# A change to a kernel

A Trainium2 kernel in raw Bass. Each change is traced through the code before it is run; then its result is given, and at the end why.

## The inputs

From the reference program:

~~~python
D_MODEL = 1024
BATCH = 1
SEQ = 256
DEPTH = 1
DEC_BATCH = 8
DEC_SEQ = 1
PAST_LEN = 2048
PAGE_SIZE = 128
D_MIX = D_MODEL
D_GMLP = D_MIX // 2
D_LRU = D_MIX - D_GMLP
GMLP_GROUPS = 4
GMLP_GROUP_DIM = D_GMLP // GMLP_GROUPS
CHUNK = 128
LRU_HEADS = 8
LRU_HEAD_DIM = D_LRU // LRU_HEADS
CONV_W = 4
LRU_C = 8.0
N_EXPERTS = 32
TOP_K = 4
D_FF_EXPERT = D_MODEL
SWIGLU_LIMIT = 7.0
SWIGLU_ALPHA = 1.702
PLE_DIM = 256
EPS = 1e-6
D_IN = 2 * D_GMLP + 2 * D_LRU
kernel_name = "hymba_gmlp_rglru_moe_decode_step"
F32 = jnp.float32
_drawn_inputs = setup_inputs
def setup_inputs(seed: int = 0) -> dict:
    key = jax.random.key(seed)
    ks = iter(jax.random.split(key, 40))
    nrm = lambda shape, s=1.0: jax.random.normal(next(ks), shape, F32) * s
    gain = lambda shape: 1.0 + nrm(shape, 0.05)
    u = jax.random.uniform(next(ks), (DEPTH, D_LRU), F32, 0.9, 0.999)
    s_root = u ** (1.0 / LRU_C)
    lam = jnp.log(s_root) - jnp.log1p(-s_root)
    return {
        "x_prompt": nrm((BATCH, SEQ, D_MODEL)),
        "x_sample": nrm((DEC_BATCH, DEC_SEQ, D_MODEL)),
        "state_conv": nrm((DEPTH, DEC_BATCH, CONV_W - 1, D_LRU)),
        "state_lru": nrm((DEPTH, DEC_BATCH, D_LRU), 0.5),
        "p_prompt": nrm((DEPTH, BATCH, SEQ, PLE_DIM)),
        "p_sample": nrm((DEPTH, DEC_BATCH, DEC_SEQ, PLE_DIM)),
        "g_mix": gain((DEPTH, D_MODEL)),
        "w_in": nrm((DEPTH, D_MODEL, D_IN), D_MODEL ** -0.5),
        "g_v": gain((DEPTH, D_GMLP)),
        "w_s": nrm((DEPTH, GMLP_GROUPS, CHUNK, CHUNK), 0.5 * CHUNK ** -0.5),
        "b_s": 1.0 + nrm((DEPTH, GMLP_GROUPS, CHUNK), 0.1),
        "conv_w": nrm((DEPTH, CONV_W, D_LRU), CONV_W ** -0.5),
        "conv_b": nrm((DEPTH, D_LRU), 0.01),
        "w_a": nrm((DEPTH, LRU_HEADS, LRU_HEAD_DIM, LRU_HEAD_DIM), LRU_HEAD_DIM ** -0.5),
        "b_a": nrm((DEPTH, LRU_HEADS, LRU_HEAD_DIM), 0.01),
        "w_x": nrm((DEPTH, LRU_HEADS, LRU_HEAD_DIM, LRU_HEAD_DIM), LRU_HEAD_DIM ** -0.5),
        "b_x": nrm((DEPTH, LRU_HEADS, LRU_HEAD_DIM), 0.01),
        "lam": lam,
        "g_oa": gain((DEPTH, D_GMLP)),
        "g_ob": gain((DEPTH, D_LRU)),
        "w_out": nrm((DEPTH, D_MIX, D_MODEL), D_MIX ** -0.5),
        "g_ffn": gain((DEPTH, D_MODEL)),
        "w_r": nrm((DEPTH, D_MODEL, N_EXPERTS), D_MODEL ** -0.5),
        "b_r": nrm((DEPTH, N_EXPERTS), 0.01),
        "w1": nrm((DEPTH, N_EXPERTS, D_MODEL, 2 * D_FF_EXPERT), D_MODEL ** -0.5),
        "b1": nrm((DEPTH, N_EXPERTS, 2 * D_FF_EXPERT), 0.01),
        "w2": nrm((DEPTH, N_EXPERTS, D_FF_EXPERT, D_MODEL), D_FF_EXPERT ** -0.5),
        "b2": nrm((DEPTH, N_EXPERTS, D_MODEL), 0.01),
        "g_ple": gain((DEPTH, D_MODEL)),
        "w_pg": nrm((DEPTH, D_MODEL, D_MODEL), D_MODEL ** -0.5),
        "b_pg": nrm((DEPTH, D_MODEL), 0.01),
        "w_pp": nrm((DEPTH, PLE_DIM, D_MODEL), PLE_DIM ** -0.5),
        "g_final": gain((D_MODEL,)),
    }
def setup_inputs(seed=0):
    import zlib
    import numpy as np
    out = dict(_drawn_inputs(seed))
    spreads = {}
    factors = {'b_a': 21.362,
     'b_x': 5.457,
     'b_r': 2.996,
     'b1': 8.0,
     'b2': 8.0,
     'g_ple': 8.0,
     'b_pg': 64.0}
    for name, (base, spread) in spreads.items():
        noise = np.random.default_rng([zlib.crc32(name.encode()), seed]).standard_normal(out[name].shape)
        drawn = base * np.exp(spread * noise) if base else spread * noise
        out[name] = __import__('jax').numpy.asarray(drawn.astype(out[name].dtype))
    for name, factor in factors.items():
        out[name] = (out[name] * factor).astype(out[name].dtype)
    return out
~~~

## The kernel

This version passes the check below. Parts that the changes do not touch are left out, as marked.

~~~python
from contextlib import ExitStack
import concourse.bass as bass
from concourse import mybir
ALU = mybir.AluOpType
ACT = mybir.ActivationFunctionType
AX = mybir.AxisListType
F32 = mybir.dt.float32
BF16 = mybir.dt.bfloat16
I32 = mybir.dt.int32
P = 128
VECTOR_ROWS = {"g_mix": (0, 8), "g_ffn": (8, 8), "g_ple": (16, 8), "conv_w": (24, 16), "conv_b": (40, 4),
               "lam": (44, 4), "b_a": (48, 4), "b_x": (52, 4), "g_oa": (56, 4), "g_ob": (60, 4)}
N_VECTOR_ROWS = 64
def decode_step(nc, a, out):
    SEQ, D = a["x_prompt"].shape[1:]
    NS = a["x_sample"].shape[0]
    DL = a["state_lru"].shape[2]
    NE, FF2 = a["w1"].shape[1], a["w1"].shape[3]
    FF = FF2 // 2
    PLE = a["w_pp"].shape[1]
    TAPS = a["conv_w"].shape[1]
    HEADS, HD = a["w_a"].shape[1], a["w_a"].shape[2]
    GROUPS = a["w_s"].shape[1]
    EPS = 1e-6
    LRU_C = 8.0
    LIMIT, ALPHA = 7.0, 1.702
    TOP_K = 4
    T = SEQ + NS
    TILES = [(t, P) for t in range(SEQ // P)] + [(SEQ // P, NS)]
    NT = len(TILES)
    KD = D // P
    NB = DL // P
    HALF = 512
    assert D == 2 * HALF and FF == D and SEQ == 2 * P and GROUPS == NB and HD * 2 == P
    CAP = 64
    MAX_ROUNDS = -(-T // CAP)
    STEPS = NE * MAX_ROUNDS
    W1_SLOTS, W2_SLOTS = KD, FF // P // 2
    SLOTS = W1_SLOTS + W2_SLOTS
    PARTS = 3
    with ExitStack() as ctx:
        def sb(name, shape, dt=F32, stack=ctx):
            return stack.enter_context(nc.sbuf_tensor(name, shape, dt))
        def sem(name):
            return ctx.enter_context(nc.semaphore(name))
        bank = [ctx.enter_context(nc.psum_tensor(f"bank{i}", [P, HALF], F32)) for i in range(8)]
        ring = sb("ring", [P, SLOTS, FF2])
        h = sb("h", [P, NT, D])
        hn = sb("hn", [P, NT, D])
        nT = sb("nT", [P, KD, T])
        b1_parts = sb("b1_parts", [P, FF2], BF16)
        ident = sb("ident", [P, P])
# ... lines 53 to 73 left out
        NL = NE + TOP_K
# ... lines 75 to 109 left out
        lamt = sb("lamt", [P, 8, NB], stack=mix)
        wr = sb("wr", [P, KD, NE], stack=mix)
        b2 = sb("b2", [NE, D], stack=mix)
        br = sb("br", [NE, 1], stack=mix)
# ... lines 114 to 119 left out
        wpick = sb("wpick", [P, NT, 2 * CAP], stack=moe)
        wpickT = sb("wpickT", [P, T], stack=moe)
        b1_pick = sb("b1_pick", [P, CAP], BF16, stack=moe)
        xgT = sb("xgT", [P, KD, CAP], stack=moe)
        gmin = sb("gmin", [P, HALF], stack=moe)
        uclip = sb("uclip", [P, HALF], stack=moe)
# ... lines 126 to 141 left out
        b1_rows = hn[0:NE, :, :].rearrange("p t d -> p (t d)")[:, 0:FF2]
        w_in = [ring[:, 2 * g:2 * g + 2, :].rearrange("p s n -> p (s n)").rearrange("p (k n) -> p k n", k=KD)
                for g in range(4)]
        w_out = ring[:, W1_SLOTS:SLOTS, :].rearrange("p s n -> p (s n)").rearrange("p (k n) -> p k n", k=KD)
        w_pg = ring[:, 0:4, :].rearrange("p s n -> p (s n)").rearrange("p (k n) -> p k n", k=KD)
        w_pp = ring[:, 4, :].rearrange("p (k n) -> p k n", k=PLE // P)
        x_in = sem("x_in")
# ... lines 149 to 159 left out
        p_in = sem("p_in")
# ... lines 161 to 245 left out
        spread = sem("spread")
        h_added = sem("h_added")
        p_turned = sem("p_turned")
        pT_ready = sem("pT_ready")
# ... lines 250 to 256 left out
        def vcol(name, k):
            return vecT[:, VECTOR_ROWS[name][0] + k:VECTOR_ROWS[name][0] + k + 1]
        def halves(n):
            return slice(n * HALF, (n + 1) * HALF)
        block = ctx.enter_context(nc.Block())
        @block.sync
        def _(sp):
# ... lines 264 to 269 left out
            def load_slot(j, e):
                if j < W1_SLOTS:
                    src = a["w1"][0][bass.ds(e, 1)][:, j * P:(j + 1) * P, :].rearrange("e p n -> p (e n)")
                    sp.dma_start(ring[:, j, :], src).then_inc(slot_in[j], 16)
                else:
                    m = j - W1_SLOTS
                    src = a["w2"][0][bass.ds(e, 1)][:, 2 * m * P:(2 * m + 2) * P, :].rearrange(
                        "e (q p) n -> p (e q) n", p=P)
                    sp.dma_start(ring[:, j, :].rearrange("p (q n) -> p q n", q=2), src).then_inc(slot_in[j], 16)
            for j in range(SLOTS):
                if j < W1_SLOTS:
# ... lines 281 to 307 left out
            def link(ins):
                pool_count[0] += 1
                ins.then_inc(pool_done, 1)
                pool.wait_ge(pool_done, pool_count[0])
# ... lines 312 to 334 left out
        def _(act):
            count = [0]
            def link(ins):
                count[0] += 1
                ins.then_inc(act_done, 1)
                act.wait_ge(act_done, count[0])
            def load(dst, src, s, single_elements=False):
                act.dma_start(dst, src, allow_slow_non_contiguous=single_elements).then_inc(s, 16)
            for name, (r0, n) in VECTOR_ROWS.items():
                src = a[name][0]
                if name in ("b_a", "b_x"):
                    src = src.rearrange("(r q) j -> r (q j)", q=2)
                elif name == "conv_w":
                    src = src.rearrange("k (r j) -> (k r) j", j=P)
                else:
                    src = src.rearrange("(r j) -> r j", j=P)
                load(vrows[r0:r0 + n, :], src, vec_in)
            load(past[0:3 * NS, :], a["state_conv"][0].rearrange("b k d -> (b k) d"), past_in)
            load(past[3 * NS:3 * NS + NS, :], a["state_lru"][0], past_in)
            act.wait_ge(zeroed, 4)
            for dst, name in ((wab, "w_a"), (wxb, "w_x")):
                src = a[name][0].rearrange("(b q) i j -> q i b j", q=2)
                for q in range(2):
                    load(dst[HD * q:HD * (q + 1), :, HD * q:HD * (q + 1)], src[q], gates_in)
            load(ws[:], a["w_s"][0].rearrange("g t s -> t g s"), ws_in)
            load(gv[:], a["g_v"][0].partition_broadcast(P), gv_in)
# ... lines 361 to 367 left out
            def row_rms(stage, junk_rows):
                for t, rows in TILES:
                    if stage == 1:
                        act.wait_ge(h_mixed, t + 1)
                    link(act.activation(junk_rows[0:rows, :], h[0:rows, t, :], ACT.Square,
                                        accum_out=sumsq[0:rows, t:t + 1]))
                act.activation(rms[:], sumsq[:], ACT.Sqrt, bias=eps_col[:], scale=1.0 / D).then_inc(rms_ready, 1)
            def take_nT(stage, gain):
                for k in range(1, KD, 2):
                    act.wait_ge(hn_turned, stage * KD + k + 1)
                    act.activation(nT[:, k, :], bank[4 + k % 4][:, 0:T], ACT.Identity,
                                   scale=vcol(gain, k)).then_inc(nT_act, 1)
# ... lines 380 to 385 left out
            act.activation(lamt[:, 2, :], lamt[:, 1, :], ACT.Exp, scale=-1.0).then_inc(lam_exp_ready, 1)
            act.wait_ge(hn_turned, KD)
            load(b1_rows, a["b1"][0], b1_in)
            act.wait_ge(turned, 3)
            act.activation(wsT[:].rearrange("p g t -> p (g t)"), bank[2][:], ACT.Copy).then_inc(wsT_ready, 1)
            def take_z(first, count_, body):
                for b in range(first, first + count_):
                    act.wait_ge(z_made, b + 1)
                    body(b % NB, bank[b % 4])
            def to_xpad(blk, z):
                act.activation(xpad[:, blk, 3:3 + SEQ], z[:, 0:SEQ], ACT.Copy).then_inc(z_taken, 1)
                act.activation(xpad[:, blk, 3 + SEQ:].rearrange("p (s k) -> p s k", k=4)[:, :, 3], z[:, SEQ:T],
                               ACT.Copy).then_inc(z_taken, 1)
            def gelu_to(dst):
                def body(blk, z):
                    act.activation(dst[:, blk, :], z[:, 0:T], ACT.Gelu_apprx_tanh).then_inc(z_taken, 2)
                return body
# ... lines 403 to 475 left out
            with act.Fori(0, n) as i:
# ... lines 477 to 480 left out
                act.wait_ge(wpick_turned, i + 1)
                act.activation(wpickT[:], bank[0][:, 0:T], ACT.Copy).then_inc(wpickT_ready, 1)
                act.wait_ge(slots_free, (i + 1) * SLOTS)
                act.activation(y[:], bank[2][:], ACT.Copy).then_inc(y_ready, 1)
# ... lines 485 to 488 left out
            load(gfin[:], a["g_final"].partition_broadcast(P), rows_in)
            act.wait_ge(h_added, (n + 1) * (2 * NT))
            for t, rows in TILES:
                link(act.activation(gate[0:rows, t, :], h[0:rows, t, :], ACT.Square,
# ... lines 493 to 515 left out
        def _(dve):
            count = [0]
            def link(ins):
                count[0] += 1
                ins.then_inc(dve_done, 1)
                dve.wait_ge(dve_done, count[0])
# ... lines 522 to 534 left out
            def norm_rows(stage):
                dve.wait_ge(rms_ready, stage + 1)
                link(dve.reciprocal(rstd[:], rms[:]))
                for t, rows in TILES:
                    dve.tensor_scalar(hn[0:rows, t, :], h[0:rows, t, :], rstd[0:rows, t:t + 1], None, ALU.mult
                                      ).then_inc(hn_ready, 1)
            def take_nT(stage, gain):
                for k in range(0, KD, 2):
                    dve.wait_ge(hn_turned, stage * KD + k + 1)
                    dve.tensor_scalar(nT[:, k, :], bank[4 + k % 4][:, 0:T], vcol(gain, k), None, ALU.mult
                                      ).then_inc(nT_dve, 1)
            norm_rows(0)
# ... lines 547 to 555 left out
            L = [lamt[:, j, :] for j in range(8)]
            lam = vecT[:, VECTOR_ROWS["lam"][0]:VECTOR_ROWS["lam"][0] + NB]
            link(dve.tensor_scalar(L[0], lam, -1.0, None, ALU.mult))
            link(dve.tensor_tensor(L[1], lam, L[0], ALU.max))
            dve.tensor_scalar(L[0], L[0], 0.0, None, ALU.max).then_inc(lam_abs_ready, 1)
            dve.wait_ge(lam_exp_ready, 1)
            link(dve.tensor_scalar(L[3], L[2], 2.0, None, ALU.add))
            link(dve.reciprocal(L[3], L[3]))
            link(dve.tensor_tensor(L[2], L[2], L[3], ALU.mult))
            link(dve.tensor_tensor(L[3], L[2], L[2], ALU.mult))
            link(dve.memset(L[4], 1.0 / 17))
            for odd in range(15, 0, -2):
                link(dve.tensor_tensor(L[4], L[4], L[3], ALU.mult))
                link(dve.tensor_scalar(L[4], L[4], 1.0 / odd, None, ALU.add))
            link(dve.tensor_tensor(L[4], L[4], L[2], ALU.mult))
            link(dve.scalar_tensor_tensor(out=L[5], in0=L[4], scalar=2.0, in1=L[0], op0=ALU.mult, op1=ALU.add))
            link(dve.tensor_scalar(L[6], L[5], LRU_C, None, ALU.mult))
            dve.tensor_scalar(L[7], L[5], -LRU_C, None, ALU.mult).then_inc(decay_ready, 1)
            for blk in range(NB):
                dve.wait_ge(z_taken, 2 * (blk + 1))
# ... lines 576 to 590 left out
            dve.wait_ge(lru_act, NB)
            link(dve.tensor_scalar(conv[:, :, 0:T], th[:], 1.0, None, ALU.add))
            link(dve.reciprocal(conv[:, :, 0:T], conv[:, :, 0:T]))
            dve.scalar_tensor_tensor(out=th[:], in0=th[:], scalar=2.0, in1=conv[:, :, 0:T],
# ... lines 595 to 635 left out
            for g in range(GROUPS):
                dve.tensor_scalar(w00_diag[0:NS, g, :], ident[0:NS, 0:NS], w00[0:NS, g:g + 1], None, ALU.mult)
            dve.tensor_scalar(bs_rows[:, SEQ:T], ones[0:GROUPS, 0:NS], bs_rows[:, 0:1], None, ALU.mult
                              ).then_inc(bs_ready, 1)
            for blk in range(NB):
# ... lines 641 to 677 left out
            for t in range(NT):
                link(dve.max(top[:, t, :], lg[:, t, :]))
            dve.tensor_scalar(negmax[:], top[:, :, TOP_K], -1.0, None, ALU.mult).then_inc(negmax_ready, 1)
            for t in range(NT):
                link(dve.match_replace(left[:, t, :], top[:, t, :], lg[:, t, :], -3.0e38))
            link(dve.tensor_tensor(picked[:], left[:, :, 0:NE], lg[:, :, 0:NE], ALU.is_lt))
            dve.tensor_copy(picked_b[:], picked[:]).then_inc(picked_ready, 1)
            dve.wait_ge(ex_ready, NT)
            link(dve.tensor_tensor(cw[:], ex[:], picked[:], ALU.mult))
            link(dve.tensor_reduce(exsum[:], cw[:], AX.X, ALU.add))
            link(dve.reciprocal(exsum[:], exsum[:]))
            for t in range(NT):
                ins = dve.tensor_scalar(cw[:, t, :], cw[:, t, :], exsum[:, t:t + 1], None, ALU.mult)
            ins.then_inc(cw_ready, 1)
            dve.wait_ge(places_made, 1)
            dve.tensor_copy(slot1[:, 0:2, :], bank[2][:, 0:2 * NE].rearrange("p (t e) -> p t e", t=2))
            link(dve.tensor_copy(slot1[0:NS, 2, :], bank[2][0:NS, 2 * NE:3 * NE]))
            for rows, tt in ((P, slice(0, 2)), (NS, slice(2, 3))):
                link(dve.scalar_tensor_tensor(out=slot1[0:rows, tt, :], in0=slot1[0:rows, tt, :], scalar=1.0,
                                              in1=picked[0:rows, tt, :], op0=ALU.add, op1=ALU.mult))
            for r in range(MAX_ROUNDS):
                cols = slice(r * NE, (r + 1) * NE)
                shift = -1.0 - CAP * r
                dve.tensor_scalar(pos[:, 0:2, cols], slot1[:, 0:2, :], shift, None, ALU.add)
                for q in range(PARTS):
                    dve.tensor_scalar(pos[32 * q:32 * q + NS, 2, cols], slot1[0:NS, 2, :], shift, None, ALU.add)
                dve.tensor_copy(share[:, 0:2, cols], cw[:, 0:2, :])
                dve.tensor_copy(share[0:NS, 2, cols], cw[0:NS, 2, :])
                for q in range(PARTS):
                    dve.tensor_copy(expert_pick[NE * q:NE * (q + 1), cols], ident[0:NE, 0:NE])
            link(dve.memset(expert_pick[0:PARTS * NE, STEPS:STEPS + 1], 0.0))
            link(dve.tensor_reduce(rounds[:, 0:1], bank[3][:, 0:NE], AX.X, ALU.max))
            for r in range(1, MAX_ROUNDS):
                dve.memset(rounds[:, r:r + 1], float(CAP * r))
            link(dve.memset(rounds[:, 6:7], 0.0))
            link(dve.tensor_scalar(rounds[:, 1:MAX_ROUNDS], rounds[:, 1:MAX_ROUNDS], rounds[:, 0:1], None, ALU.is_lt))
            link(dve.tensor_reduce(rounds[:, 6:7], rounds[:, 1:MAX_ROUNDS], AX.X, ALU.add))
            dve.tensor_scalar(n_steps[:, 0:1], rounds[:, 6:7], float(NE), float(NE), ALU.mult, ALU.add)
            dve.tensor_scalar(n_steps[:, 1:2], rounds[:, 6:7], float(NE), None, ALU.mult).then_inc(steps_ready, 1)
            for t, rows in TILES:
                dve.wait_ge(b2_made, t + 1)
                for m in range(2):
                    src = bank[4 + 2 * t + m] if t < 2 else bank[m]
                    ins = dve.tensor_tensor(h[0:rows, t, halves(m)], src[0:rows, :], h[0:rows, t, halves(m)], ALU.add)
                ins.then_inc(b2_added, 1)
            dve.wait_ge(stored, 16 * 6)
            dve.wait_ge(steps_ready, 1)
            dve.memset(xs_parts[:], 0.0).then_inc(moe_zeroed, 1)
            dve.memset(y[:], 0.0).then_inc(y_ready, 1)
            dve.memset(wpickT[:], 0.0).then_inc(wpickT_ready, 1)
            def make_pick(step):
                for t, rows in ((0, P), (1, P), (2, PARTS * 32)):
                    ins = dve.tensor_scalar(pick[0:rows, t, :], slot_no[0:rows, 0:CAP],
                                            pos[0:rows, t, bass.ds(step, 1)], None, ALU.is_equal)
                ins.then_inc(pick_ready, 1)
            def make_b1_pick(step):
                dve.tensor_scalar(b1_pick[0:PARTS * NE, :], ones_b[0:PARTS * NE, 0:CAP],
                                  expert_pick[0:PARTS * NE, bass.ds(step, 1)], None, ALU.mult
                                  ).then_inc(b1_pick_ready, 1)
            def make_xgT(step):
                dve.wait_ge(gathered, step + 1)
                dve.tensor_tensor(xgT[:], bank[3][:].rearrange("p (k s) -> p k s", k=KD),
                                  g_ffn_wide, ALU.mult).then_inc(xgT_ready, 1)
            g0 = VECTOR_ROWS["g_ffn"][0]
            g_ffn_wide = vecT[:, g0:g0 + KD].unsqueeze(2).to_broadcast([P, KD, CAP])
            make_pick(0)
            make_b1_pick(0)
            dve.wait_ge(parts_r, NT)
            dve.wait_ge(parts_h, 2 * NT)
            dve.tensor_tensor(xs_parts[64:64 + NS, :], hn[0:NS, 2, :], xs_mid[:], ALU.subtract
                              ).then_inc(xs_low_ready, 1)
            make_xgT(0)
            def add_tile(t, rows, products, added):
                dve.wait_ge(spread, products)
                dve.wait_ge(h_added, added)
                for m in range(2):
                    src = bank[4 + 2 * (t % 2) + m]
                    dve.tensor_tensor(h[0:rows, t, halves(m)], src[0:rows, :], h[0:rows, t, halves(m)], ALU.add
                                      ).then_inc(h_added, 1)
            n = dve.value_load(n_steps[0:1, 0:1], min_val=NE, max_val=STEPS)
            with dve.Fori(0, n) as i:
                dve.wait_ge(gathered, i + 1)
                make_pick(i + 1)
                dve.wait_ge(wpick_turned, i)
                for t, rows in TILES:
                    ins = dve.tensor_scalar(wpick[0:rows, t, :], slot_no[0:rows, :],
                                            pos[0:rows, t, bass.ds(i, 1)], share[0:rows, t, bass.ds(i, 1)],
                                            ALU.is_equal, ALU.mult)
                ins.then_inc(wpick_ready, 1)
                dve.wait_ge(gate_made, i + 1)
                dve.wait_ge(sig_ready, i)
                dve.tensor_scalar(gmin[:], bank[0][:], LIMIT, None, ALU.min).then_inc(gmin_ready, 1)
                dve.wait_ge(slots_free, i * SLOTS + W1_SLOTS)
                dve.tensor_scalar(uclip[:], bank[1][:], LIMIT, -LIMIT, ALU.min, ALU.max).then_inc(uclip_ready, 1)
                make_b1_pick(i + 1)
                add_tile(0, P, i * NT + 1, i * 2 * NT)
                dve.wait_ge(gmin_ready, i + 1)
                dve.wait_ge(uclip_ready, i + 1)
                dve.scalar_tensor_tensor(out=gu[:], in0=uclip[:], scalar=1.0, in1=gmin[:], op0=ALU.add,
                                         op1=ALU.mult).then_inc(gu_ready, 1)
                dve.wait_ge(sig_ready, i + 1)
                dve.wait_ge(act_turned, i)
                dve.wait_ge(gu_ready, i + 1)
                dve.tensor_tensor(act_sb[:], gu[:], sig[:], ALU.mult).then_inc(act_ready, 1)
                make_xgT(i + 1)
                add_tile(1, P, i * NT + 2, i * 2 * NT + 2)
                add_tile(2, NS, i * NT + 3, i * 2 * NT + 4)
            add_tile(0, P, n * NT + 1, n * 2 * NT)
            add_tile(1, P, n * NT + 2, n * 2 * NT + 2)
            add_tile(2, NS, n * NT + 3, n * 2 * NT + 4)
            norm_rows(2)
            take_nT(2, "g_ple")
            dve.wait_ge(rows_in, 32)
            for t, rows in TILES:
                dve.wait_ge(plegate_made, t + 1)
                for m in range(2):
                    if t < 2:
                        ins = dve.tensor_tensor(gate[:, t, halves(m)], bank[2 * t + m][:], bpg[:, halves(m)], ALU.add)
                    else:
                        link(dve.tensor_tensor(gate[0:NS, t, halves(m)], bank[4][32 * m:32 * m + NS, :],
                                               bpg[0:NS, halves(m)], ALU.add))
                        ins = dve.tensor_tensor(gate[0:NS, t, halves(m)], bank[4][64 + 32 * m:64 + 32 * m + NS, :],
                                                gate[0:NS, t, halves(m)], ALU.add)
                ins.then_inc(plebias_ready, 1)
            for t, rows in TILES:
                dve.wait_ge(plegate_ready, t + 1)
                dve.wait_ge(pw_ready, 6)
                link(dve.tensor_tensor(gate[0:rows, t, :], gate[0:rows, t, :], pw[0:rows, t, :], ALU.mult))
                dve.tensor_tensor(h[0:rows, t, :], gate[0:rows, t, :], h[0:rows, t, :], ALU.add).then_inc(h_final, 1)
            for t, rows in TILES:
                dve.wait_ge(rms_ready, 3 + t + 1)
                link(dve.reciprocal(rstd[0:rows, t:t + 1], rms[0:rows, t:t + 1]))
                dve.scalar_tensor_tensor(out=hn[0:rows, t, :], in0=h[0:rows, t, :], scalar=rstd[0:rows, t:t + 1],
                                         in1=gfin[0:rows, :], op0=ALU.mult, op1=ALU.mult).then_inc(y_final, 1)
        @block.tensor
        def _(pe):
            def turn_rows(stage):
                for k in range(KD):
                    if k >= 4:
                        pe.wait_ge(nT_act if k % 2 else nT_dve, stage * (KD // 2) + (k - 4) // 2 + 1)
                    for t, rows in TILES:
                        if k == 0:
                            pe.wait_ge(hn_ready, stage * NT + t + 1)
                        ins = pe.transpose(bank[4 + k % 4][:, t * P:t * P + rows], hn[0:rows, t, k * P:(k + 1) * P],
                                           ident[0:rows, 0:rows])
                    ins.then_inc(hn_turned, 1)
            def wait_nT(stage, k):
                pe.wait_ge(nT_act if k % 2 else nT_dve, stage * (KD // 2) + k // 2 + 1)
            pe.wait_ge(consts, 1)
            pe.wait_ge(vec_in, 16 * len(VECTOR_ROWS))
            pe.transpose(bank[0][:, 0:N_VECTOR_ROWS], vrows[:], ident[0:N_VECTOR_ROWS, 0:N_VECTOR_ROWS]
                         ).then_inc(turned, 1)
            turn_rows(0)
            pe.wait_ge(past_in, 32)
            for blk in range(NB):
                ins = pe.transpose(bank[1][:, blk * 32:(blk + 1) * 32], past[:, blk * P:(blk + 1) * P],
                                   ident[0:32, 0:32])
            ins.then_inc(turned, 1)
            pe.wait_ge(consts, 3 + GROUPS)
            for g in range(GROUPS):
                ins = pe.transpose(bank[2][:, g * P:(g + 1) * P], ws[:, g, :], ident[:])
            ins.then_inc(turned, 1)
            def project(b):
                g, blk = b // NB, b % NB
                if blk == 0:
                    pe.wait_ge(win_in[g], 16)
                if b >= 4:
                    pe.wait_ge(z_taken, 2 * (b - 3))
                elif b == 0:
                    pe.wait_ge(vecT_ready, 1)
                elif b == 1:
                    pe.wait_ge(pastT_ready, 1)
                elif b == 2:
                    pe.wait_ge(wsT_ready, 1)
                for k in range(KD):
                    wait_nT(0, k)
                    ins = pe.matmul(bank[b % 4][:, 0:T], w_in[g][:, k, blk * P:(blk + 1) * P], nT[:, k, :],
                                    start=(k == 0), stop=(k == KD - 1))
                ins.then_inc(z_made, 1)
            def gates(w, first):
                for blk in range(NB):
                    pe.wait_ge(xc_ready, blk + 1)
                    if first:
                        pe.wait_ge(gates_taken, blk + 1)
                    pe.matmul(bank[4 + blk][:, 0:T], w[:, blk, :], xc[:, blk, :], start=True, stop=True
                              ).then_inc(gates_made, 1)
# ... lines 864 to 902 left out
                for t in range(2):
                    pe.matmul(s[:, t * P:(t + 1) * P], vt[:, t, cols], wsT[:, g, :], start=False, stop=False,
                              skip_group_check=True)
                pe.matmul(s[:, SEQ:T], vt[0:NS, 2, cols], w00_diag[0:NS, g, :], start=False, stop=True,
                          skip_group_check=True).then_inc(s_made, 1)
            pe.wait_ge(wout_in, 16)
            def mixed(t, k, first, last):
                src = ya[:, k, :] if k < NB else yb[:, k - NB, :]
                for m in range(2):
                    ins = pe.matmul(bank[4 + 2 * t + m][:], src[:, t * P:(t + 1) * P], w_out[:, k, halves(m)],
                                    start=first, stop=last)
                return ins
            pe.wait_ge(ybrms_ready, NB)
            for blk in range(NB):
                pe.wait_ge(yb_ready, blk + 1)
                mixed(0, NB + blk, blk == 0, False)
            for g in range(GROUPS):
                pe.wait_ge(yasq_ready, g + 1)
                pe.matmul(bank[g][:, 0:T], ones[:], xc[:, g, :], start=True, stop=True).then_inc(yass_made, 1)
            for blk in range(NB):
                mixed(1, NB + blk, blk == 0, False)
            for t in range(2):
                for g in range(GROUPS):
                    pe.wait_ge(ya_ready, g + 1)
                    ins = mixed(t, g, False, g == GROUPS - 1)
                ins.then_inc(mixed_made, 1)
            def small_tile(dst, lhs, w, chunks):
                for c in range(chunks // 2):
                    for q in range(2):
                        for m in range(2):
                            k = q * (chunks // 2) + c
                            r0 = 32 * (2 * q + m)
                            ins = pe.matmul(dst[r0:r0 + NS, :], lhs(k), w[:, k, halves(m)], start=(c == 0),
                                            stop=(c == chunks // 2 - 1), skip_group_check=True)
                return ins
            pe.wait_ge(yarms_ready, NB)
            small_tile(bank[0], lambda k: (ya[:, k, :] if k < NB else yb[:, k - NB, :])[:, SEQ:T], w_out, KD
                       ).then_inc(mixed_made, 1)
            pe.wait_ge(h_mixed, NT)
            turn_rows(1)
            pe.wait_ge(router_in, 48)
            for k in range(KD):
                wait_nT(1, k)
                ins = pe.matmul(bank[0][0:NE, 0:T], wr[:, k, :], nT[:, k, :], start=(k == 0), stop=(k == KD - 1))
            ins.then_inc(logits_made, 1)
            pe.wait_ge(logT_ready, 1)
            for t, rows in TILES:
                ins = pe.transpose(bank[1][0:rows, t * NE:(t + 1) * NE], logT[:, t * P:t * P + rows], ident[0:NE, 0:NE])
            ins.then_inc(lg_turned, 1)
            pe.wait_ge(picked_ready, 1)
            pe.wait_ge(consts, 2)
            for t, rows in TILES:
                for s in range(t + 1):
                    rows_s = TILES[s][1]
                    lhs = before_b if s == t else ones_b
                    pe.matmul(bank[2][0:rows, t * NE:(t + 1) * NE], lhs[0:rows_s, 0:rows], picked_b[0:rows_s, s, :],
                              start=(s == 0), stop=(s == t), skip_group_check=True)
            for s, rows_s in TILES:
                ins = pe.matmul(bank[3][:, 0:NE], ones_b[0:rows_s, :], picked_b[0:rows_s, s, :], start=(s == 0),
                                stop=(s == NT - 1))
            ins.then_inc(places_made, 1)
            pe.wait_ge(cw_ready, 1)
            for t, rows in TILES:
                ins = pe.transpose(bank[0][0:NE, t * P:t * P + rows], cw[0:rows, t, :], ident[0:rows, 0:rows])
            ins.then_inc(cw_turned, 1)
            pe.wait_ge(cwT_ready, 1)
            for t, rows in TILES:
                for m in range(2):
                    dst = bank[4 + 2 * t + m] if t < 2 else bank[m]
                    ins = pe.matmul(dst[0:rows, :], cwT[:, t * P:t * P + rows], b2[:, halves(m)], start=True, stop=True)
                ins.then_inc(b2_made, 1)
            def gather(step):
                pe.wait_ge(pick_ready, step + 1)
                for k in range(KD):
                    cols = slice(k * P, (k + 1) * P)
                    dst = bank[3][:, k * CAP:(k + 1) * CAP]
                    for t in range(2):
                        for q in range(PARTS):
                            pe.matmul(dst, x_parts[:, q, t, cols], pick[:, t, :], start=(t == 0 and q == 0),
                                      stop=False, skip_group_check=True)
                    ins = pe.matmul(dst, xs_parts[0:32 * PARTS, cols], pick[0:32 * PARTS, 2, :], start=False,
                                    stop=True, skip_group_check=True)
                ins.then_inc(gathered, 1)
            def scatter(t, rows):
                for m in range(2):
                    r = slice(CAP * m, CAP * (m + 1))
                    ins = pe.matmul(bank[4 + 2 * (t % 2) + m][0:rows, :], wpickT[r, t * P:t * P + rows], y[r, :],
                                    start=True, stop=True)
                ins.then_inc(spread, 1)
            pe.wait_ge(parts_ready, 2)
            pe.wait_ge(parts_h, 2 * NT + 1)
            pe.wait_ge(xs_low_ready, 1)
            pe.wait_ge(steps_ready, 1)
            n = pe.value_load(n_steps[0:1, 0:1], min_val=NE, max_val=STEPS)
            gather(0)
            pe.wait_ge(b2_added, NT)
            with pe.Fori(0, n) as i:
                pe.wait_ge(b1_pick_ready, i + 1)
                pe.wait_ge(wpickT_ready, i + 1)
                pe.wait_ge(uclip_ready, i)
                for part in range(2):
                    for m in range(2):
                        r = slice(CAP * m, CAP * (m + 1))
                        c = part * FF + m * HALF
                        pe.matmul(bank[part][r, :], b1_pick[0:PARTS * NE, :], b1_parts[0:PARTS * NE, c:c + HALF],
                                  start=True, stop=False, skip_group_check=True)
                pe.wait_ge(xgT_ready, i + 1)
                for k in range(W1_SLOTS):
                    pe.wait_ge(slot_in[k], (i + 1) * 16)
                    for part in range(2):
                        for m in range(2):
                            r = slice(CAP * m, CAP * (m + 1))
                            c = part * FF + m * HALF
                            ins = pe.matmul(bank[part][r, :], xgT[:, k, :], ring[:, k, c:c + HALF],
                                            start=False, stop=(k == W1_SLOTS - 1), skip_group_check=True)
                        if part == 0 and k == W1_SLOTS - 1:
                            ins.then_inc(gate_made, 1)
                    ins.then_inc(slots_free, 1)
                pe.wait_ge(y_ready, i + 1)
                pe.wait_ge(h_added, i * 2 * NT)
                scatter(0, P)
                scatter(1, P)
                pe.wait_ge(actT_ready, i)
                gather(i + 1)
                pe.wait_ge(h_added, i * 2 * NT + 2)
                scatter(2, NS)
                pe.wait_ge(act_ready, i + 1)
                pe.wait_ge(xgT_ready, i + 2)
                for c in range(HALF // P):
                    ins = pe.transpose(bank[3][:, c * P:(c + 1) * P], act_sb[:, c * P:(c + 1) * P], ident[:])
                ins.then_inc(act_turned, 1)
                pe.wait_ge(wpick_ready, i + 1)
                pe.wait_ge(gmin_ready, i + 1)
                for t, rows in TILES:
                    ins = pe.transpose(bank[0][:, t * P:t * P + rows], wpick[0:rows, t, :], ident[0:rows, 0:rows])
                ins.then_inc(wpick_turned, 1)
                pe.wait_ge(actT_ready, i + 1)
                for j in range(W2_SLOTS):
                    pe.wait_ge(slot_in[W1_SLOTS + j], (i + 1) * 16)
                    for q in range(2):
                        f = 2 * j + q
                        half = (f % 4) * P + (f // 4) * CAP
                        for m in range(2):
                            c = q * D + m * HALF
                            ins = pe.matmul(bank[2][CAP * m:CAP * (m + 1), :], actT[:, half:half + CAP],
                                            ring[:, W1_SLOTS + j, c:c + HALF], start=(f == 0),
                                            stop=(f == FF // P - 1), skip_group_check=True)
                    ins.then_inc(slots_free, 1)
            pe.wait_ge(y_ready, n + 1)
            pe.wait_ge(wpickT_ready, n + 1)
            pe.wait_ge(h_added, n * 2 * NT)
            scatter(0, P)
            scatter(1, P)
            pe.wait_ge(h_added, n * 2 * NT + 2)
            scatter(2, NS)
            pe.wait_ge(p_in, 32)
            for k in range(PLE // P):
                for t, rows in TILES:
                    ins = pe.transpose(bank[k][:, t * P:t * P + rows], p_rows[0:rows, t, k * P:(k + 1) * P],
                                       ident[0:rows, 0:rows])
                ins.then_inc(p_turned, 1)
            pe.wait_ge(pT_ready, PLE // P)
            pe.wait_ge(wpp_in, 16)
            for t in range(2):
                for k in range(PLE // P):
                    for m in range(2):
                        ins = pe.matmul(bank[2 * t + m][:], pT[:, k, t * P:(t + 1) * P], w_pp[:, k, halves(m)],
                                        start=(k == 0), stop=(k == PLE // P - 1))
                ins.then_inc(pw_made, 1)
            pe.wait_ge(pw_ready, 2)
            for k in range(PLE // P):
                for m in range(2):
                    ins = pe.matmul(bank[0][32 * m:32 * m + NS, :], pT[:, k, SEQ:T], w_pp[:, k, halves(m)],
                                    start=(k == 0), stop=(k == PLE // P - 1), skip_group_check=True)
            ins.then_inc(pw_made, 1)
            turn_rows(2)
            pe.wait_ge(wpg_in, 16)
            pe.wait_ge(pw_ready, 6)
            for t in range(2):
                for k in range(KD):
                    wait_nT(2, k)
                    for m in range(2):
                        ins = pe.matmul(bank[2 * t + m][:], nT[:, k, t * P:(t + 1) * P], w_pg[:, k, halves(m)],
                                        start=(k == 0), stop=(k == KD - 1))
                ins.then_inc(plegate_made, 1)
            small_tile(bank[4], lambda k: nT[:, k, SEQ:T], w_pg, KD).then_inc(plegate_made, 1)
_INS = ["x_prompt", "x_sample", "state_conv", "state_lru", "p_prompt", "p_sample", "g_mix", "w_in", "g_v", "w_s",
        "b_s", "conv_w", "conv_b", "w_a", "b_a", "w_x", "b_x", "lam", "g_oa", "g_ob", "w_out", "g_ffn", "w_r",
        "b_r", "w1", "b1", "w2", "b2", "g_ple", "w_pg", "b_pg", "w_pp", "g_final"]
def kernel(**inputs):
    import numpy as np
    import concourse.bacc as bacc
    from concourse.bass_utils import run_bass_kernel_spmd
    nc = bacc.Bacc("TRN2", target_bir_lowering=False, num_devices=1)
    arrays, ins, outs = {}, {}, {}
    for name in _INS:
        x = np.ascontiguousarray(inputs[name])
        arrays[f"in_{name}"] = x
        ins[name] = nc.dram_tensor(f"in_{name}", x.shape, mybir.dt.from_np(x.dtype), kind="ExternalInput").ap()
    depth, samples, past, lru = inputs["state_conv"].shape
    chunk = inputs["w_s"].shape[2]
    gmlp = inputs["g_v"].shape[1]
    prompts = inputs["x_prompt"].shape[0]
    shapes = {
        "y_prompt": inputs["x_prompt"].shape,
        "y_sample": inputs["x_sample"].shape,
        "v_prompt": (depth, prompts, chunk, gmlp),
        "conv_prompt": (depth, prompts, past, lru),
        "lru_prompt": (depth, prompts, lru),
        "v_sample": (depth, samples, 1, gmlp),
        "conv_sample": (depth, samples, past, lru),
        "lru_sample": (depth, samples, lru),
    }
    for name, shape in shapes.items():
        outs[name] = nc.dram_tensor(f"out_{name}", shape, F32, kind="ExternalOutput").ap()
    decode_step(nc, ins, outs)
    r = run_bass_kernel_spmd(nc, [arrays], core_ids=[0])
    return tuple(r.results[0][f"out_{name}"] for name in shapes)
~~~

## The check

Each version is built for the chip and then run in the instruction-level simulator with its race detector on. The run must end, and the outputs must be finite and agree with the reference within bounds. A version can fail by a data race, a semaphore race, a deadlock, NaN or inf, wrong values, a read of memory that it has not written, or a refusal by the build. The simulator fills memory that was never written with NaN and refuses most reads of bytes that still belong to an earlier tile.

## Change 1, to the kernel above

~~~diff
--- before.py
+++ after.py
@@ -747,11 +747,11 @@
             dve.tensor_tensor(xs_parts[64:64 + NS, :], hn[0:NS, 2, :], xs_mid[:], ALU.subtract
                               ).then_inc(xs_low_ready, 1)
             make_xgT(0)
-            def add_tile(t, rows, products, added):
+            def add_tile(t, rows, first_bank, products, added):
                 dve.wait_ge(spread, products)
                 dve.wait_ge(h_added, added)
                 for m in range(2):
-                    src = bank[4 + 2 * (t % 2) + m]
+                    src = bank[first_bank + m]
                     dve.tensor_tensor(h[0:rows, t, halves(m)], src[0:rows, :], h[0:rows, t, halves(m)], ALU.add
                                       ).then_inc(h_added, 1)
             n = dve.value_load(n_steps[0:1, 0:1], min_val=NE, max_val=STEPS)
@@ -770,7 +770,7 @@
                 dve.wait_ge(slots_free, i * SLOTS + W1_SLOTS)
                 dve.tensor_scalar(uclip[:], bank[1][:], LIMIT, -LIMIT, ALU.min, ALU.max).then_inc(uclip_ready, 1)
                 make_b1_pick(i + 1)
-                add_tile(0, P, i * NT + 1, i * 2 * NT)
+                add_tile(0, P, 4, i * NT + 1, i * 2 * NT)
                 dve.wait_ge(gmin_ready, i + 1)
                 dve.wait_ge(uclip_ready, i + 1)
                 dve.scalar_tensor_tensor(out=gu[:], in0=uclip[:], scalar=1.0, in1=gmin[:], op0=ALU.add,
@@ -780,11 +780,11 @@
                 dve.wait_ge(gu_ready, i + 1)
                 dve.tensor_tensor(act_sb[:], gu[:], sig[:], ALU.mult).then_inc(act_ready, 1)
                 make_xgT(i + 1)
-                add_tile(1, P, i * NT + 2, i * 2 * NT + 2)
-                add_tile(2, NS, i * NT + 3, i * 2 * NT + 4)
-            add_tile(0, P, n * NT + 1, n * 2 * NT)
-            add_tile(1, P, n * NT + 2, n * 2 * NT + 2)
-            add_tile(2, NS, n * NT + 3, n * 2 * NT + 4)
+                add_tile(1, P, 6, i * NT + 2, i * 2 * NT + 2)
+                add_tile(2, NS, 4, i * NT + 3, i * 2 * NT + 4)
+            add_tile(0, P, 4, n * NT + 1, n * 2 * NT)
+            add_tile(1, P, 6, n * NT + 2, n * 2 * NT + 2)
+            add_tile(2, NS, 0, n * NT + 3, n * 2 * NT + 4)
             norm_rows(2)
             take_nT(2, "g_ple")
             dve.wait_ge(rows_in, 32)
@@ -971,7 +971,7 @@
                     dst = bank[4 + 2 * t + m] if t < 2 else bank[m]
                     ins = pe.matmul(dst[0:rows, :], cwT[:, t * P:t * P + rows], b2[:, halves(m)], start=True, stop=True)
                 ins.then_inc(b2_made, 1)
-            def gather(step):
+            def gather(step, added=None):
                 pe.wait_ge(pick_ready, step + 1)
                 for k in range(KD):
                     cols = slice(k * P, (k + 1) * P)
@@ -980,13 +980,15 @@
                         for q in range(PARTS):
                             pe.matmul(dst, x_parts[:, q, t, cols], pick[:, t, :], start=(t == 0 and q == 0),
                                       stop=False, skip_group_check=True)
+                    if k == KD - 1 and added is not None:
+                        pe.wait_ge(h_added, added)
                     ins = pe.matmul(dst, xs_parts[0:32 * PARTS, cols], pick[0:32 * PARTS, 2, :], start=False,
                                     stop=True, skip_group_check=True)
                 ins.then_inc(gathered, 1)
-            def scatter(t, rows):
+            def scatter(t, rows, first_bank):
                 for m in range(2):
                     r = slice(CAP * m, CAP * (m + 1))
-                    ins = pe.matmul(bank[4 + 2 * (t % 2) + m][0:rows, :], wpickT[r, t * P:t * P + rows], y[r, :],
+                    ins = pe.matmul(bank[first_bank + m][0:rows, :], wpickT[r, t * P:t * P + rows], y[r, :],
                                     start=True, stop=True)
                 ins.then_inc(spread, 1)
             pe.wait_ge(parts_ready, 2)
@@ -1020,12 +1022,11 @@
                     ins.then_inc(slots_free, 1)
                 pe.wait_ge(y_ready, i + 1)
                 pe.wait_ge(h_added, i * 2 * NT)
-                scatter(0, P)
-                scatter(1, P)
+                scatter(0, P, 4)
+                scatter(1, P, 6)
                 pe.wait_ge(actT_ready, i)
-                gather(i + 1)
-                pe.wait_ge(h_added, i * 2 * NT + 2)
-                scatter(2, NS)
+                gather(i + 1, i * 2 * NT + 2)
+                scatter(2, NS, 4)
                 pe.wait_ge(act_ready, i + 1)
                 pe.wait_ge(xgT_ready, i + 2)
                 for c in range(HALF // P):
@@ -1051,10 +1052,9 @@
             pe.wait_ge(y_ready, n + 1)
             pe.wait_ge(wpickT_ready, n + 1)
             pe.wait_ge(h_added, n * 2 * NT)
-            scatter(0, P)
-            scatter(1, P)
-            pe.wait_ge(h_added, n * 2 * NT + 2)
-            scatter(2, NS)
+            scatter(0, P, 4)
+            scatter(1, P, 6)
+            scatter(2, NS, 0)
             pe.wait_ge(p_in, 32)
             for k in range(PLE // P):
                 for t, rows in TILES:
~~~

### Trace

1. The diff, hunk by hunk.
   - DVE `add_tile` gains `first_bank` and reads `bank[first_bank + m]`.
   - DVE loop calls: tile 0 bank 4, tile 1 bank 6, tile 2 bank 4. These equal the old `4 + 2 * (t % 2)`.
   - DVE calls after the loop: banks 4, 6 and, for tile 2, bank 0 (old: 4).
   - PE `gather(step, added=None)`: an optional `h_added` wait before the last matmul of k = 7.
   - PE `scatter` gains `first_bank`.
   - PE loop: the wait `h_added >= i*2*NT + 2` moves from after `gather(i + 1)` to inside it.
   - PE after the loop: `scatter(2, NS, 0)` writes banks 0 and 1, and the wait `h_added >= n*2*NT + 2` is gone.

2. Names and shapes. NT = 3, so 2*NT = 6. Every `add_tile` call now passes five arguments and every `scatter` call three; `gather(0)` takes the default None. Tile 2 has NS = 8 rows; `bank[0][0:8, :]` and `bank[1][0:8, :]` are 512 fp32 columns, one bank each. PE writes them, DVE reads one PSUM tensor plus `h` in SBUF. These operands are legal.

3. Can the moved wait in `gather` deadlock? At i = 0, PE issues scatter(0), raising `spread` to 1, and scatter(1), raising it to 2. It then waits `pick_ready >= 2`, which DVE reaches by `make_pick(1)` near the top of its trip after `gathered >= 1` from `gather(0)`. The new wait is `h_added >= 2`. DVE gets to `add_tile(0, P, 4, 1, 0)` after `gate_made`, `slots_free >= 8` and `make_b1_pick(1)`. Those come from PE work already issued. `make_xgT(1)`, which needs `gathered >= 2`, stands after `add_tile(0)`. No cycle on the first trip.

4. A middle trip, i = 10. PE waits for `h_added >= 62`. DVE enters the trip having made 60; `add_tile(0, P, 4, 31, 60)` needs `spread >= 31`, given by this trip's scatter(0), and raises the count to 62. The last trip, i = n - 1, has the same form: 6(n-1) + 2. `gather(n)` uses a `pick` that `make_pick(n)` has made. The waits can all be met.

5. Does scatter(2) in the loop still follow the reads of banks 4 and 5? The wait precedes the last matmul of the gather, and scatter(2) comes later in PE program order. `h_added` at 6i + 2 needs both increments attached to the two DVE adds of tile 0, and only DVE increments it. Banks 4 and 5 are therefore read out before tile 2 overwrites them. Bank 3 is untouched by the wait: the group stays open in it between two of its matmuls, and no other start is issued there in between.

6. After the loop, are banks 0 and 1 free when `scatter(2, NS, 0)` starts? Bank 0 last held the turned `wpick`, copied by ACT in `act.activation(wpickT[:], bank[0][:, 0:T], ACT.Copy).then_inc(wpickT_ready, 1)`. PE waits `wpickT_ready >= n + 1`, counting the initial memset as one, so that copy is done. Bank 1 was last read by the `uclip` instruction; PE waited `act_ready >= n`, and `act_sb` comes after `gu`, which follows `uclip_ready`. Both banks are free for the write. The data read, `wpickT` and `y`, are covered by `wpickT_ready` and `y_ready >= n + 1`.

7. Does dropping the wait harm banks 4 to 7? Scatter(0) and scatter(1) stand behind `h_added >= 6n`, meaning all adds of trip n - 1 are done. Tile 2 no longer touches bank 4, so the removed wait protected only that reuse. That side closes.

8. Who touches banks 0 and 1 next? On PE, directly after `scatter(2, NS, 0)`:
   `pe.wait_ge(p_in, 32)` and then
   `pe.transpose(bank[k][:, t * P:t * P + rows], p_rows[...], ident[...])` for k = 0, 1.
   With t = 0, 1, 2 these fill columns 0 to 263 of bank 0 and then bank 1, partitions 0 to 127. Rows 0 to 7 are among them.
   On DVE, `add_tile(2, NS, 0, n * NT + 3, n * 2 * NT + 4)` waits `spread >= 3n + 3` and `h_added >= 6n + 4`, then reads `bank[0][0:8, :]` and `bank[1][0:8, :]`.

9. Does anything order that DVE read before the PE transposes? PE's waits from `spread` reaching 3n + 3 to the first transpose are only `p_in >= 32`. That semaphore is raised by the loads of `p_rows`; its issuing lines are left out. A load needs to wait for its own buffer, and nothing printed ties it to `h_added` past 6n. The last `h_added` value PE waits for is 6n, whereas the tile 2 adds bring it to 6n + 6. The wait for `pT_ready` comes after these transposes. `hn_ready`, which does follow the adds through `norm_rows(2)`, is waited for only in `turn_rows(2)`, later still.

10. Was this safe before? Tile 2 then sat in banks 4 and 5, whose next PE writer is `turn_rows(2)`, behind `hn_ready` from DVE's `norm_rows(2)`. Banks 0 and 1 had no DVE reader at that place. The move creates the overlap.

11. How does timing fall? DVE must first finish four 512-column adds for tiles 0 and 1, each an fp32 two-input operation with a PSUM source. PE goes from scatter(2) straight into short transposes once `p_in` is complete. So the transposes of bank 0 would usually land before or during the DVE read. The Trainium skill's PSUM page says a TensorE write and a VectorE access on one bank and quadrant at once is a collision that the hardware does not arbitrate. Tile 2 values would also be spoiled, but the unordered pair is met first.

12. Remaining places. `pw` matmuls to bank 0 and `bank[2 * t + m]` stand behind `pT_ready` and `pw_ready`. ACT's `h_added >= (n + 1) * 6` still counts correctly, since six increments are made after the loop.

13. Weighing. The loop changes hold: the moved wait is satisfiable and still guards bank 4. The fault is after the loop, where PE transposes `p_rows` into banks 0 and 1 with no wait for DVE's tile 2 adds out of them. Only a hidden dependence of the `p_in` loads on the final `h_added` could save it, and no printed line gives that. The forecast is a data race on bank 0.

Verdict before the run: it fails with a data race (chance of passing: 5 in 100).

### Result

The version failed with a data race.

~~~text
PsumBankConflict: PSUM bank conflict (core 0): PE WRITE(bank0) and the earlier DVE READ(bank0) both use PSUM bank 0, partitions 0-31, and nothing orders them: the earlier instruction is DVE instruction #836 and engine PE is only synchronized with DVE instructions through #831.
Prior Instruction I-1201 : DVE TensorTensor wait:S[h_added]>=R[DVE_tmp_1198] out=[dt.float32@h_set+2048:[[3072, 8], [1, 512]]] in=[dt.float32@bank0_set:[[512, 8], [1, 512]], dt.float32@h_set+2048:[[3072, 8], [1, 512]]] op=AluOpType.add  update:S[h_added]++1
Current Instruction I-2048 :  PE Matmult wait:S[p_in]>=32 out=[dt.float32@bank0_set:[[512, 128], [1, 128]]] in=[dt.float32@ident_set:[[128, 128], [1, 128]], dt.float32@p_rows_set:[[768, 128], [1, 128]]] start_tensor_calc=True stop_tensor_calc=True is_transpose=True tile_size=(128, 128) tile_position=(0, 0) 
~~~

## Trying a fix

Step 9 found it: the DVE read is tile 2's first add, `h_set+2048`; PE's `Matmult` is the first `p_rows` transpose, waiting only for `p_in`. Bank 1 has the same gap. PE needs `h_added` at 6n + 6 before transposing; waiting there keeps tile 2 in banks 0 and 1.

~~~diff
--- before.py
+++ after.py
@@ -1056,4 +1056,5 @@
             scatter(1, P, 6)
             scatter(2, NS, 0)
+            pe.wait_ge(h_added, n * 2 * NT + 2 * NT)
             pe.wait_ge(p_in, 32)
             for k in range(PLE // P):
~~~

The wait counts all six adds after the loop, so tile 2's reads of both banks end before either transpose. DVE needs only `spread` up to 3n + 3, which the three scatters supply before the wait, so no cycle forms. The count 6n + 6 is the final one that ACT also awaits. The remaining risk is a second fault hidden in the loop's moved wait, which the trace found sound. Chance of passing: 93 in 100.

The patched version passed the check.

The patched version passed, so the wait for 6n + 6 cures the fault in both banks in the simulator; it was not run on a chip. PE gives up overlapping its `p_rows` transposes with the remaining tile adds. For bank 0 alone 6n + 5 would do. The forecast's "DVE needs only `spread`" leaves out `dve.wait_ge(h_added, added)`, which DVE's own earlier adds meet.

## Why change 1 failed

The deciding rule is that two engines' accesses to one PSUM bank and quadrant must be ordered. It comes from the Trainium skill's PSUM page: when a TensorE write and a VectorE read there overlap in time, the hardware does not arbitrate but raises an error, and the read mostly gets wrong data. Before the change, `hn_ready` protected tile 2's banks 4 and 5 from `turn_rows(2)`. A chip has the same unordered pair; the change was not run on one.

The trace in hindsight. The forecast was right, and steps 8 and 9 decided it. Step 11 rested on a guess about timing: transposes "would usually land before or during the DVE read", whereas the message lists the DVE read as the earlier instruction; spoiled tile 2 values were not shown. Step 9 left the `p_in` loads open because their lines are left out; the message settles that they do not order the tile 2 read before the transpose. The patched version keeps the moved wait in `gather` and still leaves out the old wait before `scatter(2, NS, 0)`; it passed in the simulator, so neither of these was the reported fault.

To carry over. When a change moves a matmul result to another PSUM bank, find the next access to the same quadrants of the new bank by an engine other than the reader, and check that something orders it after the last read of the moved result.
